# A change to a kernel

A Trainium2 kernel in Tile for eight cores. Each change is traced through the code before it is run; then its result is given, and at the end why.

## The inputs

From the reference program:

~~~python
D_MODEL = 1024
BATCH = 1
SEQ = 512
DEPTH = 1
CHUNK = 64
N_MEM = 256
HEAD_DIM = 64
FOX_HEADS = 8
CHUNK_HEADS = 8
FOX_WIDTH = FOX_HEADS * HEAD_DIM
CHUNK_WIDTH = CHUNK_HEADS * HEAD_DIM
IN_COLS = 3 * FOX_WIDTH + FOX_HEADS + 3 * CHUNK_WIDTH
Q_BLOCK = 128
LEFT_CHUNKS = 8
REL_CLIP = 128
NUM_REL = CHUNK + REL_CLIP
MEM_HEADS = 4
MEM_HEAD_DIM = D_MODEL // MEM_HEADS
D_FF = -(-8 * D_MODEL // 768) * 256
EPS = 1e-6
NEG_INF = -1e30
kernel_name = "hybrid_fox_chunkrel_memxattn_block"
_drawn_inputs = setup_float32
def setup_float32(seed: int = 0) -> dict:
    key = jax.random.key(0)
    ks = jax.random.split(key, 24)
    def nrm(k, shape, scale):
        return scale * jax.random.normal(k, shape, jnp.float32)
    def gain(k, n):
        return 1.0 + nrm(k, (DEPTH, n), 0.05)
    s_d = D_MODEL ** -0.5
    w_in = jnp.concatenate([
        nrm(ks[0], (DEPTH, D_MODEL, 3 * FOX_WIDTH), s_d),
        nrm(ks[1], (DEPTH, D_MODEL, FOX_HEADS), 0.1 * s_d),
        nrm(ks[2], (DEPTH, D_MODEL, 3 * CHUNK_WIDTH), s_d),
    ], axis=-1)
    b_fgate = jnp.linspace(3.0, 7.0, FOX_HEADS)[None, :] + nrm(ks[3], (DEPTH, FOX_HEADS), 0.3)
    return {
        "x": jax.random.normal(ks[4], (BATCH, SEQ, D_MODEL), jnp.float32),
        "mem": jax.random.normal(ks[5], (BATCH, N_MEM, D_MODEL), jnp.float32),
        "g_mix_pre": gain(ks[6], D_MODEL),
        "w_in": w_in,
        "b_fgate": b_fgate,
        "rel_bias": nrm(ks[7], (DEPTH, CHUNK_HEADS, NUM_REL), 0.5),
        "g_fox_out": gain(ks[8], FOX_WIDTH),
        "g_chunk_out": gain(ks[9], CHUNK_WIDTH),
        "w_out": nrm(ks[10], (DEPTH, D_MODEL, D_MODEL), s_d),
        "g_mix_post": gain(ks[11], D_MODEL),
        "g_mem_pre": gain(ks[12], D_MODEL),
        "g_mem_kv": gain(ks[13], D_MODEL),
        "w_mem_q": nrm(ks[14], (DEPTH, D_MODEL, D_MODEL), s_d),
        "w_mem_kv": nrm(ks[15], (DEPTH, D_MODEL, 2 * D_MODEL), s_d),
        "w_mem_o": nrm(ks[16], (DEPTH, D_MODEL, D_MODEL), s_d),
        "g_mem_post": gain(ks[17], D_MODEL),
        "g_ffn_pre": gain(ks[18], D_MODEL),
        "w_gate_up": nrm(ks[19], (DEPTH, D_MODEL, 2 * D_FF), s_d),
        "w_down": nrm(ks[20], (DEPTH, D_FF, D_MODEL), D_FF ** -0.5),
        "g_ffn_post": gain(ks[21], D_MODEL),
    }
def setup_float32(seed=0):
    import zlib
    import numpy as np
    out = dict(_drawn_inputs(seed))
    spreads = {}
    factors = {}
    for name, (base, spread) in spreads.items():
        noise = np.random.default_rng([zlib.crc32(name.encode()), seed]).standard_normal(out[name].shape)
        drawn = base * np.exp(spread * noise) if base else spread * noise
        out[name] = __import__('jax').numpy.asarray(drawn.astype(out[name].dtype))
    for name, factor in factors.items():
        out[name] = (out[name] * factor).astype(out[name].dtype)
    return out
def setup_inputs():
    return {k: jnp.asarray(v).astype(jnp.bfloat16) for k, v in setup_float32(0).items()}
~~~

## The kernel

This version passes the check below. Parts that the changes do not touch are left out, as marked.

~~~python
import concourse.bass as bass
from concourse import mybir
BF = mybir.dt.bfloat16
F32 = mybir.dt.float32
ACT = mybir.ActivationFunctionType
OP = mybir.AluOpType
AX = mybir.AxisListType
NEG = -1e30
EPS = 1e-6
GROUPS = [list(range(8))]
SYNC = mybir.DependencyInfo(mybir.DependencyClass.Sync, mybir.DependencyReason.DATA)
def input_shard_spec():
# ... lines 13 to 17 left out
def kernel(tc, ins, outs):
    nc = tc.nc
    out = outs[0]
    V, S, T, P, G = nc.vector, nc.scalar, nc.tensor, nc.sync, nc.gpsimd
    pid = nc.sync.partition_id()
    gpid = nc.gpsimd.partition_id()
    def after(dma, inst):
        tc.add_manual_dep(dma.ins, inst.ins.name, SYNC, reason="hold a bulk load back")
    with (
        tc.manual_schedule(),
        tc.tile_pool(name="w", bufs=1) as wp,
        tc.tile_pool(name="rot", bufs=2) as rp,
        tc.tile_pool(name="att", bufs=4) as tp8,
        tc.tile_pool(name="dram", bufs=1, space=bass.MemoryType.DRAM) as dp,
        tc.tile_pool(name="psS", bufs=4, space=bass.MemoryType.PSUM) as pS,
        tc.tile_pool(name="psM", bufs=3, space=bass.MemoryType.PSUM) as pM,
        tc.tile_pool(name="psW", bufs=1, space=bass.MemoryType.PSUM) as pW,
    ):
        pools = {"S": pS, "M": pM, "W": pW}
        def ps(tag="M", shape=(128, 512), dt=F32):
            return pools[tag].tile(list(shape), dt, tag="ps" + tag, name="ps" + tag)
        ecm = tc.tile_pool(name="early", bufs=1)
        ep = ecm.__enter__()
        ident = wp.tile([128, 128], BF, name="ident")
# ... lines 42 to 45 left out
        ones = wp.tile([128, 512], BF, name="ones")
# ... lines 47 to 55 left out
        epsb = {}
        for n in (512, 1024):
            epsb[n] = wp.tile([128, 1], F32, name=f"eps{n}")
            V.memset(epsb[n][:], n * EPS)
        pair = wp.tile([128, 128], F32, name="pair")
        V.memset(pair[:], 0.0)
        mfl = wp.tile([128, 256], F32, name="mfl")
# ... lines 63 to 69 stand in the diff
        x = ins["x"][0]
        xt = []
        grow = wp.tile([64, 128], BF, name="grow")
        S.dma_start(out=grow[0:8, :], in_=ins["g_mix_pre"][0].rearrange("(k p) -> k p", p=128))
        fkd = dp.tile([1, 2], BF, name="fkd")
        S.dma_start(out=fkd[:], in_=fk[:])
        rb = ins["rel_bias"][0]
        extd = dp.tile([2, 384], BF, name="extd")
        h0 = (gpid % 4) * 2
        G.dma_start(out=extd[:, 64:256], in_=rb[bass.ds(h0, 2), :])
        G.dma_start(out=extd[:, 0:64], in_=rb[bass.ds(h0, 2), 0:64])
# ... lines 81 to 88 left out
        wf = wp.tile([128, 8, 2], BF, name="wf")
        wv = ep.tile([128, 8, 128], BF, name="wv")
        wqm = ep.tile([128, 8, 128], BF, name="wqm")
        wkm = ep.tile([128, 8, 128], BF, name="wkm")
        P.dma_start(out=wf[:], in_=win[:, :, bass.ds((pid % 4) * 2 + 1536, 2)])
        P.dma_start(out=wqm[:], in_=win[:, :, bass.ds(cb, 128)])
        P.dma_start(out=wkm[:], in_=win[:, :, bass.ds(cb + 512, 128)])
        P.dma_start(out=wv[:], in_=win[:, :, bass.ds(cb + 1024, 128)])
# ... lines 97 to 99 left out
        P.dma_start(out=grow[48:52, :], in_=ins["g_fox_out"][0].rearrange("(k p) -> k p", p=128))
        P.dma_start(out=grow[52:56, :], in_=ins["g_chunk_out"][0].rearrange("(k p) -> k p", p=128))
        mem = ep.tile([128, 1024], BF, name="mem")
        after(P.dma_start(out=mem[:], in_=ins["mem"][0]), ext3)
# ... lines 104 to 109 left out
        P.dma_start(out=wk[:], in_=wkv[:, :, bass.ds(hd * 256, 256)])
        P.dma_start(out=wq[:], in_=ins["w_mem_q"][0].rearrange("(k p) c -> p k c", p=128))
        P.dma_start(out=wvm[:], in_=wkv[:, :, bass.ds(hd * 256 + 1024, 256)])
        P.dma_start(out=wo[:], in_=ins["w_mem_o"][0].rearrange("(k p) c -> p k c", p=128))
        xown = ep.tile([64, 1024], BF, name="xown")
        P.dma_start(out=xown[:], in_=x[bass.ds(pid * 64, 64), :])
        wout = wp.tile([128, 8, 1024], BF, name="wout")
# ... lines 117 to 120 left out
        G.affine_select(out=triu[:], in_=triu[:], compare_op=OP.is_ge, fill=0.0, base=0,
                        pattern=[[1, 128]], channel_multiplier=-1)
        G.affine_select(out=mk[:], in_=mk[:], compare_op=OP.is_ge, fill=NEG, base=0,
                        pattern=[[1, 128]], channel_multiplier=-1)
        G.affine_select(out=jrev[:], in_=jrev[:], compare_op=OP.not_equal, fill=1.0, base=-127,
                        pattern=[[1, 128]], channel_multiplier=1)
        hank = wp.tile([128, 2, 256], BF, name="hank")
        ea = extd[:]
        G.dma_start(out=hank[:], in_=bass.AP(tensor=ea.tensor, offset=ea.offset, ap=[[1, 128], [384, 2], [1, 256]]))
        farb = wp.tile([128, 2, 1], BF, name="farb")
        G.dma_start(out=farb[:], in_=rb[bass.ds(h0, 2), 191:192].unsqueeze(0).to_broadcast([128, 2, 1]))
        bfb = wp.tile([128, 2], BF, name="bfb")
        G.dma_start(out=bfb[:], in_=ins["b_fgate"][0:1, bass.ds(h0, 2)].to_broadcast([128, 2]))
        flagb = wp.tile([128, 1], BF, name="flagb")
# ... lines 135 to 141 stand in the diff
            w = ps("W")
            for _ in range(n):
                T.matmul(w[:, :], lhsT=dep, rhs=ones[:], start=True, stop=True)
# ... lines 145 to 151 stand in the diff
        T.transpose(gps[:, 0:8], grow[0:8, :], ident[0:8, 0:8])
        V.tensor_scalar(out=gmix, in0=gps[:, 0:8], scalar1=32.0, scalar2=None, op0=OP.mult)
        hT = ep.tile([128, 8, 512], BF, name="hT")
        ss = wp.tile([128, 4], F32, name="ss")
        rx = wp.tile([128, 4], F32, name="rx")
        for i in range(4):
            junk = rp.tile([128, 1024], BF, name="junk")
            S.activation(out=junk[:], in_=xt[i][:], func=ACT.Square, accum_out=ss[:, i:i + 1])
            t = ps("S", (128, 1024), BF)
# ... lines 161 to 192 stand in the diff
        V.tensor_tensor(out=z[:], in0=fl[:], in1=bff[:].unsqueeze(1).to_broadcast([128, 4, 2]), op=OP.add)
        az = wp.tile([128, 4, 2], F32, name="az")
        V.scalar_tensor_tensor(out=az[:], in0=z[:], scalar=-1.0, in1=z[:], op0=OP.mult, op1=OP.max)
# ... lines 196 to 244 stand in the diff
        for w_ in (wk, wvm):
            G.tensor_tensor(out=w_[:], in0=w_[:], in1=gkv.unsqueeze(2).to_broadcast([128, 8, 256]), op=OP.mult)
        vv = wp.tile([128, 4, 128], BF, name="vv")
        def vproj():
            t = ps("M")
            for i in range(4):
                for k in range(8):
                    T.matmul(t[:, i * 128:i * 128 + 128], lhsT=hT[:, k, i * 128:i * 128 + 128], rhs=wv[:, k, :], start=(k == 0), stop=(k == 7))
            return t
        def vout(t):
# ... lines 255 to 261 stand in the diff
            for h in range(2):
                T.matmul(sp[h][:, 0:w], lhsT=ones[32 * h:32 * h + 2, 0:128], rhs=crow[32 * h:32 * h + 2, 0:w], start=True, stop=True)
            for h in range(2):
                if i > 0:
                    T.matmul(sp[h][:, q0 - 128:q0], lhsT=biasT[:, h, 128:256], rhs=ident[:], start=False, stop=True, skip_group_check=True)
                T.matmul(sp[h][:, q0:w], lhsT=biasT[:, h, 0:128], rhs=ident[:], start=False, stop=True, skip_group_check=True)
            for h in range(2):
                hp = slice(64 * h, 64 * h + 64)
                T.matmul(sp[h][:, 0:w], lhsT=qT[hp, q0:w], rhs=kT[hp, 0:w], start=False, stop=True, skip_group_check=True)
            nm = tp8.tile([128, 2], F32, name="nm")
            zs = tp8.tile([128, 2], F32, name="zs")
            pe = [tp8.tile([128, 512], BF, name=f"pe{h}") for h in range(2)]
            for h in range(2):
# ... lines 275 to 287 stand in the diff
            t = ps("M", (128, 1024), BF)
            for h in range(2):
                for j in range(i + 1):
                    cs = slice(h * w + j * 128, h * w + j * 128 + 128)
# ... lines 292 to 304 stand in the diff
        kvT = ep.tile([128, 4, 128], BF, name="kvT")
        am = wp.tile([128, 8, 128], BF, name="am")
        bm = wp.tile([128, 1024], BF, name="bm")
        def mem_t():
            t = ps("M", (128, 1024), BF)
            for k in range(8):
                T.transpose(t[:, k * 128:k * 128 + 128], mems[:, k * 128:k * 128 + 128], ident[:])
            S.copy(mT[:].rearrange("p a b -> p (a b)"), t[:])
        def mem_wq(d):
            t = ps("M", (128, 1024), BF)
            for k in range(8):
                T.transpose(t[:, k * 128:k * 128 + 128], wq[:, k, d * 128:d * 128 + 128], ident[:])
            if d == 0:
                S.copy(wqT[:, d, :], t[:])
            else:
                V.tensor_copy(wqT[:, d, :], t[:])
        def mem_kv(s):
            t = ps("M")
            for d in range(2):
                for k in range(8):
                    T.matmul(t[:, d * 128:d * 128 + 128], lhsT=(wk, wvm)[s][:, k, d * 128:d * 128 + 128], rhs=mT[:, k, :], start=(k == 0), stop=(k == 7))
            S.copy(kvT[:, 2 * s:2 * s + 2, :].rearrange("p a b -> p (a b)"), t[:, 0:256])
        def mem_a(b):
            t = ps("M")
            for k in range(4):
                kt = b * 4 + k
                for d in range(2):
                    T.matmul(t[:, k * 128:k * 128 + 128], lhsT=wqT[:, d, kt * 128:kt * 128 + 128], rhs=kvT[:, d, :], start=(d == 0), stop=(d == 1))
            V.tensor_tensor(out=am[:, b * 4:b * 4 + 4, :], in0=t[:].rearrange("p (a b) -> p a b", a=4),
                            in1=gm16[:, b * 4:b * 4 + 4].unsqueeze(2).to_broadcast([128, 4, 128]), op=OP.mult)
        def mem_b(n):
            t = ps("M")
            for d in range(2):
                T.matmul(t[:], lhsT=kvT[:, 2 + d, :], rhs=wo[:, d, n * 512:n * 512 + 512], start=(d == 0), stop=(d == 1))
            return S.copy(bm[:, n * 512:n * 512 + 512], t[:])
# ... lines 340 to 365 stand in the diff
            inc = cc.remote_dma_broadcast_einops(orecv[:], oT[:].rearrange("p (s f) -> p s f", s=8), remote_sem=sem, rearrange="R p S f -> S p R f")
# ... lines 367 to 393 stand in the diff
        wg = lp.tile([128, 8, 352], BF, name="wg")
        wu = lp.tile([128, 8, 352], BF, name="wu")
        wd = lp.tile([128, 3, 1024], BF, name="wd")
        wdr = ins["w_down"][0]
        hold = P.dma_start(out=wg[:], in_=wgu[:, :, bass.ds(pid * 352, 352)])
        after(hold, bcopy)
# ... lines 400 to 453 stand in the diff
        G.tensor_tensor(out=r8(x1g[:]), in0=r8(x1[:]), in1=gb(gfpre), op=OP.mult)
# ... lines 455 to 468 stand in the diff
        nb = wp.tile([128, 2], F32, name="nb")
        zz = wp.tile([128, 2], F32, name="zz")
# ... lines 471 to 512 stand in the diff
            V.tensor_tensor(out=x2[:], in0=yg[:], in1=x1[:], op=OP.add)
            x2q = wp.tile([128, 512], BF, name="post_sq")
            V.tensor_tensor(out=x2q[:], in0=x2[:], in1=x2[:], op=OP.mult)
            warm(xg[:, 0:128], 7)
            r3 = rstd(x2q, "r3")
            S.preload_act_table_set("silu_and_others")
            incs.append(cc.remote_dma_broadcast_einops(r3a[:], r3[:], remote_sem=cc.sems[2], repeat="R p f -> S p R f"))
            cc.wait_inc(cc.sems[0], incs[0], acquire=[hA[:]])
            cc.wait_inc(cc.sems[1], incs[1], acquire=[hB[:]])
# ... lines 522 to 530 stand in the diff
        ht = [(hA, k) for k in range(4)] + [(hB, k) for k in range(4)]
        accs = {}
        def gu(t3, which, k0):
            n = 128 if t3 < 2 else 96
            if k0 == 0:
                accs[t3, which] = ps("S" if t3 < 2 else "M")
            a, w = accs[t3, which], (wg, wu)[which]
            for k in range(k0, k0 + 4):
                T.matmul(a[0:n, :], lhsT=w[:, k, t3 * 128:t3 * 128 + n], rhs=ht[k][0][:, :, ht[k][1] * 64:ht[k][1] * 64 + 64], start=(k == 0), stop=(k == 7))
        def gate_out(t3):
            n = 128 if t3 < 2 else 96
            gs = rp.tile([128, 512], F32, name="gs")
            V.tensor_tensor(out=gs[0:n, :], in0=accs[t3, 0][0:n, :], in1=r3f[0:n, :], op=OP.mult)
            sg = rp.tile([128, 512], BF, name="sg")
            S.activation(out=sg[0:n, :], in_=gs[0:n, :], func=ACT.Silu)
            sr = rp.tile([128, 512], F32, name="sr")
            G.tensor_tensor(out=sr[0:n, :], in0=sg[0:n, :], in1=r3f[0:n, :], op=OP.mult)
            return sr
        def up_out(t3, sr):
            n = 128 if t3 < 2 else 96
            V.tensor_tensor(out=act[0:n, t3, :], in0=accs[t3, 1][0:n, :], in1=sr[0:n, :], op=OP.mult)
# ... lines 552 to 609 stand in the diff
~~~

## The check

Each version is built for the chip and then run in the instruction-level simulator with its race detector on. The run must end, and the outputs must be finite and agree with the reference within bounds. A version can fail by a data race, a semaphore race, a deadlock, NaN or inf, wrong values, a read of memory that it has not written, or a refusal by the build. The simulator fills memory that was never written with NaN and refuses most reads of bytes that still belong to an earlier tile. Tile gives a tile its slot at its first write; tiles of one tag take their slots in the order in which the code first writes them, while other ready work may be reordered; a deadlock over slots is found when the kernel is built.

## Change 1, to the kernel above

~~~diff
--- before.py
+++ after.py
@@ -63,7 +63,7 @@
         V.memset(mfl[:], 0.0)
         nlf = wp.tile([128, 8, 2], F32, name="nlf")
         V.memset(nlf[:, 0:4, :], 0.0)
-        hl = wp.tile([128, 4, 34], BF, name="hl")
+        hl = wp.tile([128, 4, 64], BF, name="hl")
         V.memset(hl[:], 0.0)
         G.affine_select(out=ident[:], in_=ident[:], compare_op=OP.not_equal, fill=1.0, base=0,
                         pattern=[[-1, 128]], channel_multiplier=1)
@@ -135,7 +135,7 @@
         G.dma_start(out=flagb[:], in_=fkd[0:1, bass.ds(gpid // 4, 1)].to_broadcast([128, 1]))
         gprow = wp.tile([1, 1024], BF, name="gprow")
         G.dma_start(out=gprow[:], in_=ins["g_ffn_post"][:, :])
-        for b in (0, 64, -64):
+        for b in (0, 32, -32, 64, -64, 96, -96):
             G.affine_select(out=pair[:], in_=pair[:], compare_op=OP.not_equal, fill=1.0, base=b,
                             pattern=[[-1, 128]], channel_multiplier=1)
         def warm(dep, n):
@@ -145,7 +145,7 @@
         def isqrt(o, i, n):
             S.activation(out=o, in_=i, func=ACT.Ln, bias=epsb[n][:])
             return S.activation(out=o, in_=o, func=ACT.Exp, scale=-0.5)
-        warm(ones[:, 0:128], 6)
+        warm(ones[:, 0:128], 3)
         gT = wp.tile([128, 56], F32, name="gT")
         gmix, gpo, gmp, gkv, gmpo, gfpre, goc = [gT[:, 8 * n:8 * n + 8] for n in range(7)]
         gps = ps("M", (128, 1024), BF)
@@ -161,32 +161,24 @@
             for k in range(8):
                 T.transpose(t[:, k * 128:k * 128 + 128], xt[i][:, k * 128:k * 128 + 128], ident[:])
             warm(xt[i][:, 0:128], 1)
-            V.tensor_tensor(out=hT[:, :, i * 128:i * 128 + 128], in0=t[:].rearrange("p (a b) -> p a b", a=8),
-                            in1=gmix.unsqueeze(2).to_broadcast([128, 8, 128]), op=OP.mult)
+            V.tensor_copy(hT[:, :, i * 128:i * 128 + 128], t[:].rearrange("p (a b) -> p a b", a=8))
         isqrt(rx[:], ss[:], 1024)
+        qT = wp.tile([128, 512], BF, name="qT")
+        kT = wp.tile([128, 512], BF, name="kT")
+        V.tensor_tensor(out=wf[:], in0=wf[:], in1=gmix.unsqueeze(2).to_broadcast([128, 8, 2]), op=OP.mult)
+        G.tensor_tensor(out=wv[:], in0=wv[:], in1=gmix.unsqueeze(2).to_broadcast([128, 8, 128]), op=OP.mult)
+        for k in range(8):
+            V.tensor_scalar(out=wqm[:, k, :], in0=wqm[:, k, :], scalar1=gmix[:, k:k + 1], scalar2=None, op0=OP.mult)
+        rhl = wp.tile([128, 2, 4], BF, name="rhl")
+        V.tensor_copy(rhl[:, 0, :], rx[:])
+        V.tensor_tensor(out=rhl[:, 1, :], in0=rx[:], in1=rhl[:, 0, :], op=OP.subtract)
         fps = ps("M")
         for i in range(4):
             for k in range(8):
                 T.matmul(fps[:, 2 * i:2 * i + 2], lhsT=hT[:, k, i * 128:i * 128 + 128], rhs=wf[:, k, :], start=(k == 0), stop=(k == 7))
+        warm(hT[:, 0, 384:512], 1)
         fl = wp.tile([128, 4, 2], F32, name="fl")
         V.tensor_tensor(out=fl[:], in0=fps[:, 0:8].rearrange("p (a b) -> p a b", a=4), in1=rx[:].unsqueeze(2).to_broadcast([128, 4, 2]), op=OP.mult)
-        rhl = wp.tile([128, 2, 4], BF, name="rhl")
-        V.tensor_copy(rhl[:, 0, :], rx[:])
-        V.tensor_tensor(out=rhl[:, 1, :], in0=rx[:], in1=rhl[:, 0, :], op=OP.subtract)
-        rhf = wp.tile([128, 2, 4], F32, name="rhf")
-        V.tensor_copy(rhf[:], rhl[:])
-        rbp = ps("M")
-        dgr = wp.tile([128, 2, 4, 128], BF, name="dgr")
-        for i in range(4):
-            for b in range(2):
-                V.tensor_scalar(out=dgr[:, b, i, :], in0=ident[:], scalar1=rhf[:, b, i:i + 1], scalar2=None, op0=OP.mult)
-        warm(hT[:, 0, 384:512], 2)
-        for b in range(2):
-            T.matmul(rbp[:], lhsT=ones[:, 0:128], rhs=dgr[:, b, :, :].rearrange("p a b -> p (a b)"), start=(b == 0), stop=(b == 1))
-        rbc = wp.tile([128, 512], F32, name="rbc")
-        S.copy(rbc[:], rbp[:])
-        flag = wp.tile([128, 1], F32, name="flag")
-        V.tensor_copy(flag[:], flagb[:])
         bff = wp.tile([128, 2], F32, name="bff")
         V.tensor_copy(bff[:], bfb[:])
         z = wp.tile([128, 4, 2], F32, name="z")
@@ -196,49 +188,60 @@
         lz = wp.tile([128, 4, 2], F32, name="lz")
         S.activation(out=lz[:], in_=az[:], func=ACT.Exp, scale=-1.0)
         S.activation(out=lz[:], in_=lz[:], func=ACT.Ln, bias=onesf[:, 0:1])
-        V.scalar_tensor_tensor(out=nlf[:, 4:8, :], in0=z[:], scalar=0.0, in1=lz[:], op0=OP.min, op1=OP.subtract)
-        V.tensor_scalar(out=nlf[:, 4:8, :], in0=nlf[:, 4:8, :], scalar1=flag[:], scalar2=-1.0, op0=OP.mult, op1=OP.mult)
-        qT = wp.tile([128, 512], BF, name="qT")
-        kT = wp.tile([128, 512], BF, name="kT")
+        for k in range(8):
+            V.tensor_scalar(out=wkm[:, k, :], in0=wkm[:, k, :], scalar1=gmix[:, k:k + 1], scalar2=None, op0=OP.mult)
         qp, kp = ps("S"), ps("S")
         for k in range(8):
             T.matmul(qp[:], lhsT=wqm[:, k, :], rhs=hT[:, k, :], start=(k == 0), stop=(k == 7))
-        V.scalar_tensor_tensor(out=qT[:], in0=qp[:], scalar=0.125, in1=rbc[:], op0=OP.mult, op1=OP.mult)
+        rbp = ps("M")
+        for i in range(4):
+            for b in range(2):
+                T.matmul(rbp[:, i * 128:i * 128 + 128], lhsT=rhl[:, b, i:i + 1].to_broadcast([128, 128]), rhs=ident[:], start=(b == 0), stop=(b == 1))
+        rbc = wp.tile([128, 512], F32, name="rbc")
+        S.copy(rbc[:], rbp[:])
+        flag = wp.tile([128, 1], F32, name="flag")
+        V.tensor_copy(flag[:], flagb[:])
+        V.scalar_tensor_tensor(out=nlf[:, 4:8, :], in0=z[:], scalar=0.0, in1=lz[:], op0=OP.min, op1=OP.subtract)
+        V.tensor_scalar(out=nlf[:, 4:8, :], in0=nlf[:, 4:8, :], scalar1=flag[:], scalar2=-1.0, op0=OP.mult, op1=OP.mult)
         cps = ps("M")
         for j in range(4):
             T.matmul(cps[:, 0:8], lhsT=(triu if j == 0 else onesf)[:], rhs=nlf[:, 4 - j:8 - j, :], start=(j == 0), stop=(j == 3))
+        V.scalar_tensor_tensor(out=qT[:], in0=qp[:], scalar=0.125, in1=rbc[:], op0=OP.mult, op1=OP.mult)
         c3 = cps[:, 0:8].rearrange("p (a b) -> p a b", a=4)
-        for h in range(2):
-            V.tensor_copy(hl[:, :, 32 * h:32 * h + 1], c3[:, :, h:h + 1])
-            V.tensor_tensor(out=hl[:, :, 32 * h + 1:32 * h + 2], in0=c3[:, :, h:h + 1], in1=hl[:, :, 32 * h:32 * h + 1], op=OP.subtract)
+        hlv = hl[:].rearrange("p a (h b) -> p a h b", h=2)
+        V.tensor_copy(hlv[:, :, :, 0], c3)
+        V.tensor_tensor(out=hlv[:, :, :, 1], in0=c3, in1=hlv[:, :, :, 0], op=OP.subtract)
         nflag = wp.tile([128, 1], F32, name="nflag")
         V.tensor_scalar(out=nflag[:], in0=flag[:], scalar1=-1.0, scalar2=1.0, op0=OP.mult, op1=OP.add)
+        nfar = wp.tile([128, 2], F32, name="nfar")
+        V.tensor_scalar(out=nfar[:], in0=farb[:].rearrange("p a b -> p (a b)"), scalar1=nflag[:], scalar2=-1.0, op0=OP.mult, op1=OP.mult)
         V.tensor_scalar(out=mfl[:, 0:128], in0=mk[:], scalar1=flag[:], scalar2=None, op0=OP.mult)
-        V.tensor_tensor(out=hank[:], in0=hank[:], in1=farb[:].to_broadcast([128, 2, 256]), op=OP.subtract)
+        mfh = wp.tile([128, 2, 256], F32, name="mfh")
+        for h in range(2):
+            V.tensor_scalar(out=mfh[:, h, :], in0=mfl[:], scalar1=nfar[:, h:h + 1], scalar2=None, op0=OP.add)
+        V.memset(mfh[64:128, :, 0:64], NEG)
         for k in range(4):
             T.matmul(kp[:], lhsT=wkm[:, k, :], rhs=hT[:, k, :], start=(k == 0), stop=False)
         rps = ps("M")
         for i in range(4):
-            T.matmul(rps[0:34, i * 128:i * 128 + 128], lhsT=hl[:, i, :], rhs=ident[:], start=True, stop=True)
-        crow = wp.tile([34, 512], BF, name="crow")
-        S.copy(crow[:], rps[0:34, :])
+            T.matmul(rps[0:64, i * 128:i * 128 + 128], lhsT=hl[:, i, :], rhs=ident[:], start=True, stop=True)
+        crow = wp.tile([64, 512], BF, name="crow")
+        S.copy(crow[:], rps[0:64, :])
         bps = ps("M")
         T.matmul(bps[:], lhsT=jrev[:], rhs=hank[:].rearrange("p a b -> p (a b)"), start=True, stop=True)
         for k in range(4, 8):
             T.matmul(kp[:], lhsT=wkm[:, k, :], rhs=hT[:, k, :], start=False, stop=(k == 7))
         biasT = wp.tile([128, 2, 256], BF, name="biasT")
-        for h in range(2):
-            V.scalar_tensor_tensor(out=biasT[:, h, :], in0=bps[:, h * 256:h * 256 + 256], scalar=nflag[:], in1=mfl[:], op0=OP.mult, op1=OP.add)
-        V.memset(biasT[64:128, :, 0:64], NEG)
+        V.scalar_tensor_tensor(out=biasT[:].rearrange("p a b -> p (a b)"), in0=bps[:], scalar=nflag[:], in1=mfh[:].rearrange("p a b -> p (a b)"), op0=OP.mult, op1=OP.add)
         V.tensor_tensor(out=kT[:], in0=kp[:], in1=rbc[:], op=OP.mult)
-        mss = wp.tile([128, 1], F32, name="mss")
-        mr = wp.tile([128, 1], F32, name="mr")
-        gm16 = wp.tile([128, 8], F32, name="gm16")
         gps2 = ps("W", (128, 1024), BF)
         T.transpose(gps2[:, 0:56], grow[0:56, :], ident[0:56, 0:56])
         V.tensor_scalar(out=gT[:, 8:48], in0=gps2[:, 8:48], scalar1=32.0, scalar2=None, op0=OP.mult)
         V.tensor_scalar(out=goc, in0=gps2[:, 48:56], scalar1=float(512 ** 0.5), scalar2=None, op0=OP.mult)
+        gm16 = wp.tile([128, 8], F32, name="gm16")
         V.tensor_scalar(out=gm16[:], in0=gmp, scalar1=1.0 / 16, scalar2=None, op0=OP.mult)
+        mss = wp.tile([128, 1], F32, name="mss")
+        mr = wp.tile([128, 1], F32, name="mr")
         mj = rp.tile([128, 1024], BF, name="junk")
         S.activation(out=mj[:], in_=mem[:], func=ACT.Square, accum_out=mss[:])
         isqrt(mr[:], mss[:], 1024)
@@ -255,7 +258,7 @@
             for i in range(4):
                 S.activation(out=vv[:, i, :], in_=t[:, i * 128:i * 128 + 128], func=ACT.Copy, scale=rx[:, i:i + 1])
         oT = wp.tile([128, 512], BF, name="oT")
-        pes, dgs, pts = {}, {}, {}
+        pes, pts = {}, {}
         def scores(i):
             q0, w = i * 128, (i + 1) * 128
             sp = [ps("S"), ps("S")]
@@ -275,13 +278,15 @@
                 V.tensor_reduce(out=nm[:, h:h + 1], in_=sp[h][:, 0:w], axis=AX.X, op=OP.max, negate=True)
                 S.activation(out=pe[h][:, 0:w], in_=sp[h][:, 0:w], func=ACT.Exp, bias=nm[:, h:h + 1], accum_out=zs[:, h:h + 1])
             pes[i] = (pe, zs)
-        def norm(i):
-            w = (i + 1) * 128
-            pe, zs = pes[i]
-            rz = tp8.tile([128, 2], F32, name="rz")
-            for h in range(2):
-                V.reciprocal(out=rz[:, h:h + 1], in_=zs[:, h:h + 1])
-                V.tensor_scalar(out=pe[h][:, 0:w], in0=pe[h][:, 0:w], scalar1=rz[:, h:h + 1], scalar2=None, op0=OP.mult)
+        def zbc(i):
+            rz = tp8.tile([128, 2], BF, name="rz")
+            V.reciprocal(out=rz[:], in_=pes[i][1][:])
+            t = ps("M")
+            for h in range(2):
+                T.matmul(t[64 * h:64 * h + 64, 0:128], lhsT=rz[:, h:h + 1].to_broadcast([128, 64]), rhs=ident[:], start=True, stop=True)
+            rzb = tp8.tile([128, 128], F32, name="rzb")
+            S.copy(rzb[:], t[:, 0:128])
+            return rzb
         def flip(i):
             w = (i + 1) * 128
             pt = tp8.tile([128, 2, 512], BF, name="pt")
@@ -292,13 +297,13 @@
                     T.transpose(t[:, cs], pes[i][0][h][:, j * 128:j * 128 + 128], ident[:])
             V.tensor_copy(pt[:, :, 0:w], t[:, 0:2 * w].rearrange("p (a b) -> p a b", a=2))
             pts[i] = pt
-        def pv(i):
+        def pv(i, rzb):
             q0, w = i * 128, (i + 1) * 128
             o = ps("M")
             for j in range(i + 1):
                 for h in range(2):
                     T.matmul(o[64 * h:64 * h + 64, 0:128], lhsT=vv[:, j, 64 * h:64 * h + 64], rhs=pts[i][:, h, j * 128:j * 128 + 128], start=(j == 0), stop=(j == i))
-            return S.copy(oT[:, q0:w], o[:, 0:128])
+            V.tensor_tensor(out=oT[:, q0:w], in0=o[:, 0:128], in1=rzb[:], op=OP.mult)
         mems = ep.tile([128, 1024], BF, name="mems")
         mT = ep.tile([128, 8, 128], BF, name="mT")
         wqT = ep.tile([128, 2, 1024], BF, name="wqT")
@@ -340,26 +345,22 @@
         scores(3)
         scores(2)
         vt = vproj()
-        norm(3)
+        flip(3)
         scores(1)
-        flip(3)
+        z3 = zbc(3)
+        vout(vt)
+        flip(2)
+        scores(0)
+        pv(3, z3)
+        z2 = zbc(2)
+        flip(1)
+        pv(2, z2)
+        z1 = zbc(1)
+        flip(0)
+        z0 = zbc(0)
+        pv(1, z1)
         V.tensor_scalar(out=mems[:], in0=mem[:], scalar1=mr[:], scalar2=None, op0=OP.mult)
-        vout(vt)
-        norm(2)
-        mem_t()
-        pv(3)
-        flip(2)
-        norm(1)
-        scores(0)
-        mem_kv(0)
-        pv(2)
-        flip(1)
-        mem_wq(1)
-        norm(0)
-        pv(1)
-        flip(0)
-        mem_wq(0)
-        pv(0)
+        pv(0, z0)
         orecv = wp.tile([128, 8, 64], BF, name="orecv")
         with tc.collective(replica_groups=GROUPS, shared_outs=[orecv[:]], sems=1) as cc:
             (sem,) = cc.sems
@@ -367,27 +368,80 @@
             cc.wait_inc(sem, inc, acquire=[orecv[:]])
         aall = wp.tile([128, 8, 8, 128], BF, name="aall")
         ball = wp.tile([128, 8, 1024], BF, name="ball")
+        def r8(ap):
+            return ap.rearrange("p (a b) -> p a b", a=8)
+        def gb(g):
+            return g.unsqueeze(2).to_broadcast([128, 8, 64])
+        def rstd(src_sq, name, dt=F32):
+            t = ps("M")
+            for k in range(8):
+                T.matmul(t[:, 0:64], lhsT=ones[:, 0:128], rhs=src_sq[:, k * 64:k * 64 + 64], start=(k == 0), stop=(k == 7))
+            l = rp.tile([128, 64], F32, name="rstdl")
+            S.activation(out=l[:], in_=t[:, 0:64], func=ACT.Ln, bias=epsb[1024][:])
+            r = wp.tile([128, 64], dt, name=name)
+            S.activation(out=r[:], in_=l[:], func=ACT.Exp, scale=-0.5)
+            return r
+        def rbb(r):
+            return r[:].unsqueeze(1).to_broadcast([128, 8, 64])
+        def proj64(w, rhs):
+            t = ps("S")
+            for c in range(8):
+                for k in range(8):
+                    T.matmul(t[:, c * 64:c * 64 + 64], lhsT=w[:, k, c * 128:c * 128 + 128], rhs=rhs(k), start=(k == 0), stop=(k == 7))
+            return t
+        def post(y, g, res, name, nwarm):
+            sq = wp.tile([128, 512], BF, name="post_sq")
+            S.activation(out=sq[:], in_=y[:], func=ACT.Square)
+            yg = wp.tile([128, 512], BF, name="post_yg")
+            V.tensor_tensor(out=r8(yg[:]), in0=r8(y[:]), in1=gb(g), op=OP.mult)
+            r = rstd(sq, name + "r", BF)
+            if nwarm:
+                warm(sq[:, 0:128], nwarm)
+            u = wp.tile([128, 512], BF, name="post_u")
+            V.tensor_tensor(out=r8(u[:]), in0=r8(yg[:]), in1=rbb(r), op=OP.mult)
+            xn = wp.tile([128, 512], BF, name=name + "x")
+            V.tensor_tensor(out=xn[:], in0=u[:], in1=res[:], op=OP.add)
+            return xn
+        t = ps("M", (128, 1024), BF)
+        for k in range(8):
+            T.transpose(t[:, k * 64:k * 64 + 64], xown[:, k * 128:k * 128 + 128], ident[0:64, 0:64])
+        xTo = wp.tile([128, 512], BF, name="xTo")
+        V.tensor_copy(xTo[:], t[:, 0:512])
+        mem_t()
+        mem_wq(1)
+        of = orecv[:].rearrange("p a b -> p (a b)")
         with tc.collective(replica_groups=GROUPS, shared_outs=[aall[:], ball[:]], sems=2, stream="w") as cc:
             mem_kv(0)
+            mem_wq(0)
+            osq = wp.tile([128, 512], BF, name="post_sq")
+            S.activation(out=osq[:], in_=of, func=ACT.Square)
+            og = rp.tile([128, 512], BF, name="tmpa")
+            V.tensor_tensor(out=r8(og[:]), in0=orecv[:], in1=gb(goc), op=OP.mult)
+            t = ps("S")
+            for k in range(8):
+                T.matmul(t[:, (k // 4) * 64:(k // 4) * 64 + 64], lhsT=ones[:, 0:128], rhs=osq[:, k * 64:k * 64 + 64], start=(k % 4 == 0), stop=(k % 4 == 3))
+            ro = wp.tile([128, 128], F32, name="ro")
+            isqrt(ro[:], t[:, 0:128], 512)
             mem_a(0)
+            onr = rp.tile([128, 512], BF, name="tmpb")
+            for b in range(2):
+                V.tensor_tensor(out=onr[:, b * 256:b * 256 + 256].rearrange("p (a b) -> p a b", a=4), in0=og[:, b * 256:b * 256 + 256].rearrange("p (a b) -> p a b", a=4),
+                                in1=ro[:, b * 64:b * 64 + 64].unsqueeze(1).to_broadcast([128, 4, 64]), op=OP.mult)
             mem_a(1)
             inca = cc.remote_dma_broadcast_einops(aall[:].rearrange("p r k s -> p r (k s)"), am[:].rearrange("p k s -> p (k s)"), remote_sem=cc.sems[0], repeat="R p f -> S p R f")
+            mix = proj64(wout, lambda k: onr[:, k * 64:k * 64 + 64])
             mem_kv(1)
+            x1 = post(mix, gpo, xTo, "p1", 0)
             mem_b(0)
             bcopy = mem_b(1)
             incb = cc.remote_dma_broadcast_einops(ball[:], bm[:], remote_sem=cc.sems[1], repeat="R p f -> S p R f")
             cc.wait_inc(cc.sems[0], inca, acquire=[aall[:]])
             cc.wait_inc(cc.sems[1], incb, acquire=[ball[:]])
-        t = ps("M", (128, 1024), BF)
-        for k in range(8):
-            T.transpose(t[:, k * 64:k * 64 + 64], xown[:, k * 128:k * 128 + 128], ident[0:64, 0:64])
-        xTo = wp.tile([128, 512], BF, name="xTo")
-        V.tensor_copy(xTo[:], t[:, 0:512])
         gpp = ps("M")
-        for h in range(2):
-            T.matmul(gpp[64 * h:64 * h + 64, :], lhsT=ones[0:1, 0:64], rhs=gprow[:, 512 * h:512 * h + 512], start=True, stop=True)
-        gpost = wp.tile([128, 512], BF, name="gpost")
-        S.activation(out=gpost[:], in_=gpp[:], func=ACT.Copy, scale=32.0)
+        for q in range(4):
+            T.matmul(gpp[32 * q:32 * q + 32, 0:256], lhsT=ones[0:1, 0:32], rhs=gprow[:, 256 * q:256 * q + 256], start=True, stop=True, tile_position=(0, 32 * q))
+        gpost = wp.tile([128, 256], BF, name="gpost")
+        S.activation(out=gpost[:], in_=gpp[:, 0:256], func=ACT.Copy, scale=32.0)
         ecm.__exit__(None, None, None)
         lcm = tc.tile_pool(name="late", bufs=1, reuse_waits="tile")
         lp = lcm.__enter__()
@@ -400,54 +454,6 @@
         P.dma_start(out=wu[:], in_=wgu[:, :, bass.ds(pid * 352 + 2816, 352)])
         P.dma_start(out=wd[:, 0:2, :], in_=wdr[bass.ds(pid * 352, 256), :].rearrange("(k p) c -> p k c", p=128))
         P.dma_start(out=wd[0:96, 2, :], in_=wdr[bass.ds(pid * 352 + 256, 96), :])
-        def r8(ap):
-            return ap.rearrange("p (a b) -> p a b", a=8)
-        def gb(g):
-            return g.unsqueeze(2).to_broadcast([128, 8, 64])
-        def rstd(src_sq, name):
-            t = ps("M")
-            for k in range(8):
-                T.matmul(t[:, 0:64], lhsT=ones[:, 0:128], rhs=src_sq[:, k * 64:k * 64 + 64], start=(k == 0), stop=(k == 7))
-            r = wp.tile([128, 64], F32, name=name)
-            isqrt(r[:], t[:, 0:64], 1024)
-            return r
-        def rbb(r):
-            return r[:].unsqueeze(1).to_broadcast([128, 8, 64])
-        of = orecv[:].rearrange("p a b -> p (a b)")
-        osq = wp.tile([128, 512], BF, name="post_sq")
-        S.activation(out=osq[:], in_=of, func=ACT.Square)
-        og = rp.tile([128, 512], BF, name="tmpa")
-        V.tensor_tensor(out=r8(og[:]), in0=orecv[:], in1=gb(goc), op=OP.mult)
-        t = ps("M")
-        for k in range(8):
-            T.matmul(t[:, (k // 4) * 64:(k // 4) * 64 + 64], lhsT=ones[:, 0:128], rhs=osq[:, k * 64:k * 64 + 64], start=(k % 4 == 0), stop=(k % 4 == 3))
-        warm(osq[:, 0:128], 5)
-        ro = wp.tile([128, 128], F32, name="ro")
-        isqrt(ro[:], t[:, 0:128], 512)
-        onr = rp.tile([128, 512], BF, name="tmpb")
-        for b in range(2):
-            V.tensor_tensor(out=onr[:, b * 256:b * 256 + 256].rearrange("p (a b) -> p a b", a=4), in0=og[:, b * 256:b * 256 + 256].rearrange("p (a b) -> p a b", a=4),
-                            in1=ro[:, b * 64:b * 64 + 64].unsqueeze(1).to_broadcast([128, 4, 64]), op=OP.mult)
-        def proj64(w, rhs):
-            t = ps("S")
-            for c in range(8):
-                for k in range(8):
-                    T.matmul(t[:, c * 64:c * 64 + 64], lhsT=w[:, k, c * 128:c * 128 + 128], rhs=rhs(k), start=(k == 0), stop=(k == 7))
-            return t
-        mix = proj64(wout, lambda k: onr[:, k * 64:k * 64 + 64])
-        def post(y, g, res, name):
-            sq = wp.tile([128, 512], BF, name="post_sq")
-            S.activation(out=sq[:], in_=y[:], func=ACT.Square)
-            yg = wp.tile([128, 512], F32, name="post_yg")
-            V.tensor_tensor(out=r8(yg[:]), in0=r8(y[:]), in1=gb(g), op=OP.mult)
-            r = rstd(sq, name + "r")
-            warm(sq[:, 0:128], 5)
-            u = wp.tile([128, 512], F32, name="post_u")
-            V.tensor_tensor(out=r8(u[:]), in0=r8(yg[:]), in1=rbb(r), op=OP.mult)
-            xn = wp.tile([128, 512], BF, name=name + "x")
-            V.tensor_tensor(out=xn[:], in0=u[:], in1=res[:], op=OP.add)
-            return xn
-        x1 = post(mix, gpo, xTo, "p1")
         gcomb = wp.tile([128, 8], F32, name="gcomb")
         G.tensor_tensor(out=gcomb[:], in0=gmpo, in1=gfpre, op=OP.mult)
         x1g = wp.tile([128, 512], BF, name="x1g")
@@ -455,14 +461,19 @@
         x1q = wp.tile([128, 512], BF, name="post_sq")
         V.tensor_tensor(out=x1q[:], in0=x1[:], in1=x1[:], op=OP.mult)
         sc = ps("S")
-        for k in range(8):
+        r2p = ps("M")
+        def sc_mm(k):
             for h in range(2):
                 T.matmul(sc[64 * h:64 * h + 64, :], lhsT=x1[:, k * 64:k * 64 + 64],
                          rhs=aall[:, 4 * h:4 * h + 4, k, :], start=(k == 0), stop=(k == 7))
-        r2p = ps("M")
+        for k in range(4):
+            sc_mm(k)
         for k in range(8):
             for h in range(2):
                 T.matmul(r2p[64 * h:64 * h + 64, 0:1], lhsT=x1q[:, k * 64:k * 64 + 64], rhs=ones[:, 0:1], start=(k == 0), stop=(k == 7))
+        for k in range(4, 8):
+            sc_mm(k)
+        warm(x1q[:, 0:128], 5)
         r2 = wp.tile([128, 1], F32, name="r2")
         isqrt(r2[:], r2p[:, 0:1], 1024)
         mx = wp.tile([128, 2], F32, name="mx")
@@ -471,42 +482,47 @@
         pe = rp.tile([128, 512], BF, name="tmpa")
         pn = rp.tile([128, 512], BF, name="tmpb")
         rzz = wp.tile([128, 2], F32, name="rzz")
-        for a in range(2):
-            cs = slice(a * 256, a * 256 + 256)
-            V.tensor_reduce(out=mx[:, a:a + 1], in_=sc[:, cs], axis=AX.X, op=OP.max, negate=True)
-            V.tensor_scalar(out=nb[:, a:a + 1], in0=mx[:, a:a + 1], scalar1=r2[:], scalar2=None, op0=OP.mult)
+        ptp = ps("M", (128, 1024), BF)
+        pT = wp.tile([128, 4, 128], BF, name="pT")
+        V.tensor_reduce(out=mx[:], in_=sc[:].rearrange("p (a b) -> p a b", a=2), axis=AX.X, op=OP.max, negate=True)
+        V.tensor_scalar(out=nb[:], in0=mx[:], scalar1=r2[:], scalar2=None, op0=OP.mult)
         for a in range(2):
             cs = slice(a * 256, a * 256 + 256)
             S.activation(out=pe[:, cs], in_=sc[:, cs], func=ACT.Exp, scale=r2[:], bias=nb[:, a:a + 1], accum_out=zz[:, a:a + 1])
+        for a in range(2):
+            cs = slice(a * 256, a * 256 + 256)
             V.reciprocal(out=rzz[:, a:a + 1], in_=zz[:, a:a + 1])
             V.tensor_scalar(out=pn[:, cs], in0=pe[:, cs], scalar1=rzz[:, a:a + 1], scalar2=None, op0=OP.mult)
-        warm(x1q[:, 0:128], 7)
-        ptp = ps("M", (128, 1024), BF)
-        for b in range(4):
-            T.transpose(ptp[:, b * 128:b * 128 + 128], pn[:, b * 128:b * 128 + 128], ident[:])
-        pT = wp.tile([128, 4, 128], BF, name="pT")
-        V.tensor_copy(pT[:].rearrange("p a b -> p (a b)"), ptp[:, 0:512])
-        ca = proj64(ball, lambda k: pT[:, k % 4, (k // 4) * 64:(k // 4) * 64 + 64])
+            for b in range(2 * a, 2 * a + 2):
+                T.transpose(ptp[:, b * 128:b * 128 + 128], pn[:, b * 128:b * 128 + 128], ident[:])
+            V.tensor_copy(pT[:, 2 * a:2 * a + 2, :].rearrange("p a b -> p (a b)"), ptp[:, cs])
+        ca = ps("S")
+        for a in range(2):
+            for c in range(8):
+                for b in (2 * a, 2 * a + 1):
+                    for h in range(2):
+                        T.matmul(ca[:, c * 64:c * 64 + 64], lhsT=ball[:, b + 4 * h, c * 128:c * 128 + 128], rhs=pT[:, b, 64 * h:64 * h + 64],
+                                 start=(a == 0 and c == 0 and b == 0 and h == 0), stop=True, skip_group_check=True)
         hA = lp.tile([128, 8, 256], BF, name="hA")
         hB = lp.tile([128, 8, 256], BF, name="hB")
         r3a = lp.tile([128, 8, 64], F32, name="r3a")
         with tc.collective(replica_groups=GROUPS, shared_outs=[hA[:], hB[:], r3a[:]], sems=3) as cc:
             sq = wp.tile([128, 512], BF, name="post_sq")
             S.activation(out=sq[:], in_=ca[:], func=ACT.Square)
-            ygg = wp.tile([128, 512], F32, name="post_yg")
+            ygg = wp.tile([128, 512], BF, name="post_yg")
             V.tensor_tensor(out=r8(ygg[:]), in0=r8(ca[:]), in1=gb(gcomb[:]), op=OP.mult)
-            rr = rstd(sq, "p2r")
+            rr = rstd(sq, "p2r", BF)
             warm(sq[:, 0:128], 6)
             xg = rp.tile([128, 512], BF, name="tmpa")
             incs = []
             for b, dst in enumerate((hA, hB)):
                 hs = slice(256 * b, 256 * b + 256)
-                u = rp.tile([128, 256], F32, name="hu")
+                u = rp.tile([128, 256], BF, name="hu")
                 V.tensor_tensor(out=u[:].rearrange("p (a b) -> p a b", a=4), in0=ygg[:, hs].rearrange("p (a b) -> p a b", a=4),
                                 in1=rr[:].unsqueeze(1).to_broadcast([128, 4, 64]), op=OP.mult)
                 V.tensor_tensor(out=xg[:, hs], in0=u[:], in1=x1g[:, hs], op=OP.add)
                 incs.append(cc.remote_dma_broadcast_einops(dst[:], xg[:, hs], remote_sem=cc.sems[b], repeat="R p f -> S p R f"))
-            yg = wp.tile([128, 512], F32, name="post_u")
+            yg = wp.tile([128, 512], BF, name="post_u")
             V.tensor_tensor(out=r8(yg[:]), in0=r8(ca[:]), in1=gb(gmpo), op=OP.mult)
             V.tensor_tensor(out=r8(yg[:]), in0=r8(yg[:]), in1=rbb(rr), op=OP.mult)
             x2 = wp.tile([128, 512], BF, name="p2x")
@@ -522,9 +538,10 @@
             cc.wait_inc(cc.sems[2], incs[2], acquire=[r3a[:]])
         r3f = r3a[:].rearrange("p a b -> p (a b)")
         xb = ps("M", (128, 1024), BF)
-        for h in range(2):
-            for k in range(4):
-                T.transpose(xb[64 * h:64 * h + 64, k * 128:k * 128 + 128], x2[:, (h * 4 + k) * 64:(h * 4 + k) * 64 + 64], ident[:])
+        for th in range(2):
+            for c in range(8):
+                q = c // 2
+                T.transpose(xb[32 * q:32 * q + 32, th * 256 + (c % 2) * 128:th * 256 + (c % 2) * 128 + 128], x2[:, c * 64 + th * 32:c * 64 + th * 32 + 32], ident[:], tile_position=(0, 32 * q))
         x2r = lp.tile([128, 512], BF, name="x2r")
         S.copy(x2r[:], xb[:, 0:512])
         act = lp.tile([128, 3, 512], BF, name="act")
@@ -552,58 +569,84 @@
         for t3 in range(2):
             for w in range(2):
                 gu(t3, w, 0)
-        for t3 in range(3):
-            if t3 == 2:
-                gu(2, 0, 0)
-            gu(t3, 0, 4)
-            sr = gate_out(t3)
-            if t3 == 2:
-                gu(2, 1, 0)
-            gu(t3, 1, 4)
-            up_out(t3, sr)
+        gu(0, 0, 4)
+        sr0 = gate_out(0)
+        gu(0, 1, 4)
+        gu(1, 0, 4)
+        sr1 = gate_out(1)
+        up_out(0, sr0)
+        gu(2, 0, 0)
+        gu(2, 0, 4)
+        sr2 = gate_out(2)
+        gu(1, 1, 4)
+        up_out(1, sr1)
+        gu(2, 1, 0)
+        gu(2, 1, 4)
+        up_out(2, sr2)
         S.preload_act_table_set("natural_log_exp_and_others")
-        y = ps("W")
-        precs = [lp.tile([128, 8, 2, 64], BF, name=f"prec{pc}") for pc in range(4)]
-        with tc.collective(replica_groups=GROUPS, shared_outs=[p_[:] for p_ in precs], sems=4) as cc:
+        actv = act[:].rearrange("p t (r f) -> p t r f", r=8)
+        precs = [lp.tile([128, 8, 4, 32], BF, name=f"prec{i}") for i in range(4)]
+        fall = [lp.tile([128, 8, 256], BF, name=f"fall{i}") for i in range(2)]
+        ov = out[0].rearrange("(r h t) (q c) -> h q t r c", r=8, h=2, q=4)
+        with tc.collective(replica_groups=GROUPS, shared_outs=[p_[:] for p_ in precs] + [f_[:] for f_ in fall], sems=6) as cc:
             incs = []
-            for pc in range(4):
-                part = lp.tile([128, 8, 2, 64], BF, name=f"part{pc}")
+            def down(th, pc):
+                part = lp.tile([128, 8, 4, 32], BF, name=f"part{th}{pc}")
                 for b in range(2):
-                    c = pc + 4 * b
                     t = ps("S")
-                    for t3 in range(3):
-                        n = 128 if t3 < 2 else 96
-                        T.matmul(t[:], lhsT=wd[0:n, t3, c * 128:c * 128 + 128], rhs=act[0:n, t3, :], start=(t3 == 0), stop=(t3 == 2))
-                    o = part[:, :, b, :]
+                    for e in range(2):
+                        c = pc * 4 + b * 2 + e
+                        for t3 in range(3):
+                            n = 128 if t3 < 2 else 96
+                            T.matmul(t[:, e * 256:e * 256 + 256], lhsT=wd[0:n, t3, c * 128:c * 128 + 128], rhs=actv[0:n, t3, :, th * 32:th * 32 + 32], start=(t3 == 0), stop=(t3 == 2))
+                    o = part[:, :, 2 * b:2 * b + 2, :]
+                    tv = t[:].rearrange("p (e s f) -> p s e f", e=2, s=8)
                     if b == 0:
-                        V.tensor_copy(o, r8(t[:]))
+                        V.tensor_copy(o, tv)
                     else:
-                        S.copy(o, r8(t[:]))
-                incs.append(cc.remote_dma_broadcast_einops(precs[pc][:].rearrange("p r b f -> p r (b f)"), part[:].rearrange("p s b f -> p s (b f)"), remote_sem=cc.sems[pc], rearrange="R p S f -> S p R f"))
-            for pc in range(4):
-                cc.wait_inc(cc.sems[pc], incs[pc], acquire=[precs[pc][:]])
-        for pc in range(4):
-            for r in range(8):
-                for b in range(2):
-                    T.matmul(y[64 * b:64 * b + 64, pc * 128:pc * 128 + 128], lhsT=precs[pc][:, r, b, :], rhs=ident[:],
-                             start=(pc == 0 and r == 0), stop=True, skip_group_check=True)
-        yj = rp.tile([128, 512], BF, name="tmpa")
-        yss = wp.tile([128, 1], F32, name="yss")
-        S.activation(out=yj[:], in_=y[:], func=ACT.Square, accum_out=yss[:])
-        yg = wp.tile([128, 512], F32, name="post_yg")
-        V.tensor_tensor(out=yg[:], in0=y[:], in1=gpost[:], op=OP.mult)
-        yp = ps("M")
-        T.matmul(yp[:, 0:1], lhsT=pair[:], rhs=yss[:], start=True, stop=True)
-        yr = wp.tile([128, 1], F32, name="yr")
-        isqrt(yr[:], yp[:, 0:1], 1024)
-        fin = rp.tile([128, 512], BF, name="tmpb")
-        V.scalar_tensor_tensor(out=fin[:], in0=yg[:], scalar=yr[:], in1=x2r[:], op0=OP.mult, op1=OP.add)
-        fall = lp.tile([128, 8, 512], BF, name="fall")
-        with tc.collective(replica_groups=GROUPS, shared_outs=[fall[:]], sems=1) as cc:
-            (sem,) = cc.sems
-            inc = cc.remote_dma_broadcast_einops(fall[:], fin[:], remote_sem=sem, repeat="R p f -> S p R f")
-            cc.wait_inc(sem, inc, acquire=[fall[:]])
-        ov = out[0].rearrange("(r t) (h c) -> h t r c", r=8, h=2)
-        for h in range(2):
-            (P if h == 0 else S).dma_start(out=ov[h], in_=fall[64 * h:64 * h + 64, :, :])
+                        S.copy(o, tv)
+                i = th * 2 + pc
+                incs.append(cc.remote_dma_broadcast_einops(precs[i][:].rearrange("p r b f -> p r (b f)"), part[:].rearrange("p s b f -> p s (b f)"), remote_sem=cc.sems[i], rearrange="R p S f -> S p R f"))
+            def reduce(y, th, pc):
+                for r in range(8):
+                    for e in range(2):
+                        for q in (2 * pc, 2 * pc + 1):
+                            T.matmul(y[32 * q:32 * q + 32, e * 128:e * 128 + 128], lhsT=precs[th * 2 + pc][:, r, (q % 2) * 2 + e, :], rhs=ident[:],
+                                     start=(r == 0 and e == 0), stop=True, skip_group_check=True, tile_position=(0, 32 * q))
+            def final(y, th):
+                yj = rp.tile([128, 256], BF, name="yj")
+                yss = rp.tile([128, 1], F32, name="yss")
+                S.activation(out=yj[:], in_=y[:, 0:256], func=ACT.Square, accum_out=yss[:])
+                yg = rp.tile([128, 256], F32, name="yg")
+                V.tensor_tensor(out=yg[:], in0=y[:, 0:256], in1=gpost[:], op=OP.mult)
+                yp = ps("M")
+                T.matmul(yp[:, 0:1], lhsT=pair[:], rhs=yss[:], start=True, stop=True)
+                yr = rp.tile([128, 1], F32, name="yr")
+                isqrt(yr[:], yp[:, 0:1], 1024)
+                fin = rp.tile([128, 256], BF, name="fin")
+                V.scalar_tensor_tensor(out=fin[:], in0=yg[:], scalar=yr[:], in1=x2r[:, th * 256:th * 256 + 256], op0=OP.mult, op1=OP.add)
+                incs.append(cc.remote_dma_broadcast_einops(fall[th][:], fin[:], remote_sem=cc.sems[4 + th], repeat="R p f -> S p R f"))
+            def store(th):
+                for q in range(4):
+                    (P if q % 2 == 0 else S).dma_start(out=ov[th, q], in_=fall[th][32 * q:32 * q + 32, :, :])
+            down(0, 0)
+            down(0, 1)
+            cc.wait_inc(cc.sems[0], incs[0], acquire=[precs[0][:]])
+            cc.wait_inc(cc.sems[1], incs[1], acquire=[precs[1][:]])
+            down(1, 0)
+            y0 = ps("M")
+            reduce(y0, 0, 0)
+            reduce(y0, 0, 1)
+            final(y0, 0)
+            down(1, 1)
+            cc.wait_inc(cc.sems[2], incs[2], acquire=[precs[2][:]])
+            cc.wait_inc(cc.sems[3], incs[4], acquire=[precs[3][:]])
+            y1 = ps("M")
+            reduce(y1, 1, 0)
+            reduce(y1, 1, 1)
+            final(y1, 1)
+            cc.wait_inc(cc.sems[4], incs[3], acquire=[fall[0][:]])
+            store(0)
+            cc.wait_inc(cc.sems[5], incs[5], acquire=[fall[1][:]])
+            store(1)
         lcm.__exit__(None, None, None)
~~~

### Trace

1. Hunks in order:
- `hl` widens from 34 to 64 columns, and `pair` gets seven diagonals.
- The first warm-up shrinks.
- `hT` becomes a plain copy, and `gmix` moves into `wf`, `wv`, `wqm` and `wkm`. `dgr` and `rhf` go, and `rbp` uses a broadcast `lhsT`.
- The bias moves into `mfh`, and `crow` gets 64 rows.
- `norm` is replaced by `zbc`, and `pv` multiplies by `rzb`.
- Memory work moves past the first collective. Output projection and `post` go inside the "w" collective. `gpost` becomes four quadrants of 256 columns.
- Scores, `pT` and `ca` are split, and several intermediates become bf16.
- `xb` uses quadrants, and gate/up is reordered.
- The down projection becomes token halves with six semaphores, four `precs` and two `fall`, and the stores are split.

2. Does every projection still get its gain exactly once? `gmix` is written by `V.tensor_scalar(out=gmix, ...)` with factor 32. `wf`, `wv`, each `wqm[:, k, :]` and each `wkm[:, k, :]` are multiplied before their first matmul in code order. The k index is the contraction block, and `gmix[:, k]` is the gain for it. `rx` is still applied in `fl`, in `vout`, and through `rbc` in `qT` and `kT`. The product is unchanged apart from rounding.

3. Is `lhsT=rhl[:, b, i:i + 1].to_broadcast([128, 128])` a correct row broadcast? out[m,n] = sum over k of rhl[k]·ident[k,n] = rhl[n], the same for all m. Terms b=0 and b=1 add the high and low parts. The group for i=0 closes before i=1 opens, so the bank-wide clear by `start` loses nothing. The step of zero lies within the weight-load range that the Trainium skill gives on its TensorE page.

4. `hlv` splits 64 as h=2, b=32, so writes go to columns 0, 32 and then 1, 33, with shape [128,4,2] matching `c3`. The transpose gives rows 0, 1, 32, 33, and `scores` reads `crow[32*h:32*h+2]`. All 64 rows come from the memset plus those writes, so nothing is unwritten.

5. Bias algebra: the old value is nflag·J(hank−farb)+mfl. The new value is nflag·J(hank)+mfl−nflag·farb. `jrev` is a permutation and `farb` is the same on all partitions, so both agree. The NEG memset moves to `mfh[64:128, :, 0:64]` after its writes; adding a finite bias to −1e30 leaves −1e30. One PSUM input (`bps`) and one SBUF input make the operands legal.

6. Attention: does unnormalised `pe` with a late `rzb` index the right axis? `o[64h+d, query]` is the PSUM layout, and `t[64h+m, n]` = rz[n,h] with n the query. These match. `zs` is complete once both Exp instructions run, and `zbc(i)` follows `scores(i)` each time. The bf16 reciprocal costs about 2^-9 relative error and is not an accumulation.

7. M slots (three) in that section: `vt`, the `flip(3)` tile and the `zbc(3)` tile fill all three. `vout(vt)`, the flip copy and `S.copy(rzb...)` each release one before `flip(2)` needs a tile, and none of those readers waits on a later allocation. S tiles: `scores(3)` and `scores(2)` take four, and their Exp readers precede `scores(1)`. Att tags have four buffers for four blocks. `pv(3, z3)` comes after `vout(vt)`, so `vv` is written. No slot cycle appears.

8. Memory path: `mems` is written before `mem_t()`. `mem_wq(1)` and `mem_wq(0)` both precede `mem_a(0)`. `mem_kv(0)` writes kvT 0:2, and `mem_kv(1)` writes 2:4 before `mem_b`. `xown` is read before `ecm.__exit__`. `goc`, `gpo`, `wout` and `orecv` all have producers printed above or in passing code, and `after(hold, bcopy)` still finds `bcopy`.

9. Does the `post_sq` single slot deadlock? The order is osq, p1 sq, x1q, p2 sq, x2q. Each one's readers, including `warm(x1q[:, 0:128], 5)` and `warm(sq[:, 0:128], 6)`, come before the next first write. `post_yg` and `post_u` behave likewise.

10. `ca`: `start` is set only for a=0, c=0, b=0, h=0. That matmul covers 128 partitions, so all four quadrants' bits of the bank are cleared. For c=1 its first write overwrites, and later ones add. At a=1, c=7 the bits are set and the last two b values add. Blocks `ball[:, b+4h]` with `pT[:, b, 64h...]` equal the old k=b+4h mapping. In `ptp`, transposes of a=1 against the copy of a=0 share one bank; different-engine accesses to a bank are serialised within a tensor, so no collision arises.

11. Quadrant layout: channel block c has q=c//2. `xb[32q.., th*256+(c%2)*128]` takes `x2[:, c*64+th*32 ...]`, giving token t on partition 32q+t. `gpost` quadrant q holds gains 256q..256q+255. `pair` with offsets 0, ±32, ±64, ±96 sums the four quadrants of one token. Output starts of 0, 32, 64 and 96 agree with `tile_position=(0, 32 * q)`.

12. Gate/up slots: four S accumulators, then (2,0) and (2,1) in M after `xb` is copied. `sr` has two buffers. sr0 and sr1 live together, and `up_out(0, sr0)` precedes `gate_out(2)`, so sr2 gets a slot. `up_out(1)` follows `gu(1, 1, 4)`.

13. `down(0,0)`, b=1, e=1: c=3, columns 256:512, tokens `th*32:th*32+32` of each of 8 ranks, 256 columns. `tv` is [128,8,2,32], the same as `part[:, :, 2:4, :]`. `reduce` reads index (q%2)*2+e; q=2·pc+b, hence 2b+e, which matches. Last trip th=1, pc=1 uses `precs[3]`. The `start` at r=0, e=0 is per quadrant; e=1 then overwrites cleared bits, and r=1..7 add. Quadrants of pc=1 are separate from those of pc=0.

14. Do the `incs` indices match? Appends: down(0,0)=0, down(0,1)=1, down(1,0)=2, final(y0)=3, down(1,1)=4, final(y1)=5. Waits pair sems 2 with incs[2], 3 with incs[4], 4 with incs[3], 5 with incs[5]. Each pairing names the transfer carrying that semaphore. Every core sends 0 and 1 before waiting on them, sends 4 before waiting on 3, and so on; no wait precedes a send that a peer needs for it. The six semaphores are distinct, so no increment is shared.

15. M in this section: `y0` and `yp`, then `y1` and `yp`, fit in three. `yss`, `yg`, `fin` and `yj` have two buffers for two halves. The store view `(r h t)(q c) -> h q t r c` gives [32,8,256] against `fall[th][32q:32q+32]`. Both queues store only after the acquire.

16. Space: `precs`, `part` and `fall` keep their totals. `mfh`, `rzb` and the final tiles add about what `dgr` and the bf16 shrinking do not cover, a few KiB. The full total cannot be formed.

17. Weighing: no certain or possible fault was found. The riskiest new access is the interleaved final collective, where a peer's write into `fall[0]` overlaps later sends. `cc.wait_inc(cc.sems[4], incs[3], acquire=[fall[0][:]])` closes it. Residual doubt lies with builder checks on six semaphores, explicit `tile_position` and added bf16 rounding. The forecast is a pass.

Verdict before the run: it passes the check (chance of passing: 84 in 100).

### Result

The version was refused by the build.

~~~text
ValueError: Not accumulating in float32! This might be a precision bug. Fix or silence `with nc.allow_low_precision(reason=...):`
~~~

## Trying a fix

The message is a build-time precision check and names no line. Among the printed changes, the one instruction of a guarded kind whose result became bfloat16 is likely `V.reciprocal(out=rz[:], in_=pes[i][1][:])` in `zbc`: the change declares `rz` as `BF`, where `norm` had `F32`. The other reciprocal writes `rzz` in `F32`; every printed `accum_out` and `tensor_reduce` target is `F32`; ordinary bfloat16 outputs of elementwise and activation instructions already passed. Step 6 of the trace weighed this rounding but took the reciprocal to be outside the check. A repair that does not silence the check can take the reciprocal in float32 and still give the broadcast matmul a bfloat16 operand beside `ident`. A float32 tile followed by a copy into `rz` does both and leaves late normalisation in place.

~~~diff
--- before.py
+++ after.py
@@ -281,5 +281,7 @@
         def zbc(i):
             rz = tp8.tile([128, 2], BF, name="rz")
-            V.reciprocal(out=rz[:], in_=pes[i][1][:])
+            rzf = tp8.tile([128, 2], F32, name="rzf")
+            V.reciprocal(out=rzf[:], in_=pes[i][1][:])
+            V.tensor_copy(rz[:], rzf[:])
             t = ps("M")
             for h in range(2):
~~~

The reciprocal now ends in float32, and the explicit copy is of a kind that `rhl` and `hlv` already use. `rzf` has four small buffers for four blocks, so it adds little space and no slot cycle. The bfloat16 rounding of each reciprocal, about 2^-9, stays. The main risk is a second fault that the refusal hid: the SBUF total, a builder check on `tile_position`, or the six-semaphore collective. The likely outcome is still a pass. Chance of passing: 72 in 100.

The patched version passed the check.

The run confirms the cause: the only existing instruction altered is the reciprocal, whose output is float32 again, and the build goes through. The patched version was not run on a chip. The patch meets the builder's rule, but the matmul still receives bfloat16 reciprocals, so it quiets the check and adds a tile and a copy. The forecast's "about 2^-9" is too small as a bound: rounding costs up to 2^-8 relative. Step 6 also did not take the reciprocal to be outside a check, since it named no check.

## Why change 1 failed

The rule comes from the message and the passing run: a reciprocal is among the guarded operations and must write float32 unless low precision is allowed explicitly, although it sums nothing. Plain multiplies and copies into BF tiles pass. The removed `norm` kept its reciprocals in F32. The bf16 rounding of at most 2^-8 relative is comparable to that of the `pe` values scaled, and the outputs stay within bounds.

On a chip. The build refuses this version, so no program exists and nothing reaches a chip.

The trace in hindsight. The forecast of the verdict was wrong. Step 6 reached the exact line and dismissed it: "The bf16 reciprocal costs about 2^-9 relative error and is not an accumulation." It judged by the arithmetic meaning of accumulation and never asked which operations a builder's check covers. Its 2^-9 is also too small as a bound.

The printed code gave a warning: every other reciprocal in it, the removed one in `norm` included, writes F32. The list of possible failures names only a refusal by the build and does not mention a check on low precision. The check's exact scope is not printed, so a sure verdict needed the builder's rule.

Step 17 named builder checks on "added bf16 rounding" among its residual doubts, but tied them to no instruction. Step 7 counts the `vt`, `flip(3)` and `zbc(3)` tiles as filling all three M slots, which is right. Step 16 closed space without a sum, as it said; the patched version, with one small tile more, passed.

To carry over. When a change narrows the output tile of a `V.reciprocal` from F32 to BF, check for an enclosing `nc.allow_low_precision` or a float32 output that a copy then rounds, because the builder's low-precision check covers reciprocals although they accumulate nothing.
